# A change to a kernel

A Trainium2 kernel in raw Bass. Each change is traced through the code before it is run; then its result is given, and at the end why.

## The inputs

From the reference program:

~~~python
D_MODEL = 1024
BATCH = 1
SEQ = 1024
DEPTH = 1
DEC_BATCH = 8
DEC_SEQ = 8
PAST_LEN = 8192
PAGE_SIZE = 128
N_BRANCH = 4
W_BR = D_MODEL // 2
POOL_WINDOWS = (2, 4, 8, 16)
N_POOL_GROUPS = 4
POOL_GW = W_BR // N_POOL_GROUPS
POOL_PREV = max(POOL_WINDOWS) - 1
SCONV_K = 3
CCONV_K = 31
CHUNK = 128
N_SGU_GROUPS = 4
SGU_GW = W_BR // N_SGU_GROUPS
N_MEM = 256
N_XHEADS = 4
XHEAD_DIM = D_MODEL // N_XHEADS
D_FF = 4 * D_MODEL
EPS = 1e-6
SPLIT_POINTS = (W_BR, 2 * W_BR, 3 * W_BR, 4 * W_BR, 6 * W_BR, 8 * W_BR)
PROJ_W = 8 * W_BR + N_BRANCH * D_MODEL
kernel_name = 'gated_parallel_pool_conv_sgu_conformer_decoder_step'
~~~

The reference program's inputs, by name, type and shape:

~~~text
x_prompt: float32 [1, 1024, 1024]
x_sample: float32 [8, 8, 1024]
state_pool: float32 [1, 8, 15, 512]
state_sconv: float32 [1, 8, 2, 512]
state_cconv: float32 [1, 8, 30, 512]
cache_mem_k: float32 [1, 8, 256, 4, 256]
cache_mem_v: float32 [1, 8, 256, 4, 256]
mem_prompt: float32 [1, 256, 1024]
norm_mix_g: float32 [1, 1024]
w_in: float32 [1, 1024, 8192]
pool_w: float32 [1, 4, 128, 128]
pool_scale: float32 [1, 512]
sconv_w: float32 [1, 3, 512]
sgu_ln_g: float32 [1, 512]
sgu_ln_b: float32 [1, 512]
sgu_w: float32 [1, 4, 128, 128]
sgu_b: float32 [1, 4, 128]
cconv_w: float32 [1, 31, 512]
cconv_b: float32 [1, 512]
cconv_ln_g: float32 [1, 512]
cconv_ln_b: float32 [1, 512]
w_branch: float32 [1, 4, 512, 1024]
b_gate: float32 [1, 4, 1024]
w_mix_out: float32 [1, 1024, 1024]
norm_x_g: float32 [1, 1024]
norm_mem_g: float32 [1, 1024]
w_xq: float32 [1, 1024, 1024]
w_xk: float32 [1, 1024, 1024]
w_xv: float32 [1, 1024, 1024]
w_xo: float32 [1, 1024, 1024]
norm_ffn_g: float32 [1, 1024]
w_ff1: float32 [1, 1024, 4096]
w_ff2: float32 [1, 4096, 1024]
norm_f_g: float32 [1024]
~~~

## The kernel

This version passes the check below. Parts that the changes do not touch are left out, as marked.

~~~python
from contextlib import ExitStack
import numpy as np
import concourse.bass as bass
from concourse import mybir
F32 = mybir.dt.float32
F32R = mybir.dt.float32r
ALU = mybir.AluOpType
ACT = mybir.ActivationFunctionType
AX_X = mybir.AxisListType.X
P = 128
D_MODEL = 1024
SEQ = 1024
DEC_B, DEC_L = 8, 8
N_SAMPLE = DEC_B * DEC_L
T = SEQ + N_SAMPLE
W_BR = 512
KT = D_MODEL // P
CT = W_BR // P
N_MEM = 256
MT = N_MEM // P
HEADS = 4
HEAD_DIM = D_MODEL // HEADS
D_FF = 4 * D_MODEL
EPS = 1e-6
POOL_H, SCONV_H, CCONV_H = 15, 2, 30
SCONV_K, CCONV_K = 3, 31
TOK_TILES = [(i * P, min(P, T - i * P)) for i in range(9)]
CW = 364
CHUNKS = [(0, CW), (CW, CW), (2 * CW, T - 2 * CW)]
TAIL = SEQ - 2 * CW
VA_CCW, VA_SCW, VA_PSC, VA_CCB, VA_LNG, VA_LNB, VA_N = 0, 31, 34, 35, 36, 37, 38
VB_MIX, VB_X, VB_FFN, VB_MEM, VB_GATE, VB_N = 0, 2, 4, 6, 8, 16
TILE = T * 4
REGION = KT * TILE
EXT_D = CCONV_H + SEQ + DEC_B * (CCONV_H + DEC_L)
# ... lines 36 to 42 left out
S_A = S_CU + 12
S_B = S_A + 4
S_GATE = S_B + 12
S_MIX = S_GATE + 48
S_Q = S_MIX + 8
S_XO = S_Q + 8
S_FF = S_XO + 8
S_END = S_FF + 64
N_P0 = 0
N_CV = N_P0 + 9
N_D = N_CV + 4
N_CU = N_D + 8
N_A = N_CU + 8
# ... lines 56 to 64 stand in the diff
N_XO = N_Q + 8
N_FF = N_XO + 8
# ... lines 67 to 78 stand in the diff
        self.eng, self.sem, self.n, self.i, self.per = eng, sem, 0, None, 0
    def link(self, ins):
        self.n += 1
        ins.then_inc(self.sem, 1)
        self.eng.wait_ge(self.sem, self.n if self.i is None else self.i * self.per + self.n)
# ... lines 84 to 93 left out
def _build(nc, a, o, scratch, ctx):
    base = nc.sbuf_base + (-nc.sbuf_base) % 32
    def at(name, shape, offset, dt=F32):
        return nc.alloc_sbuf_tensor_at(name, shape, dt, offset=base + offset)
    def S(name):
        return ctx.enter_context(nc.semaphore(name))
    Q = [REGION * i for i in range(5)]
# ... lines 101 to 107 left out
    tmp = [at(f"tmp{i}", [P, T], o_t + i * TILE) for i in range(3)]
    ident = at("ident", [P, P], o_c)
# ... lines 110 to 112 left out
    h_hi = at("h_hi", [P, KT, T], Q[0], F32R)
    h_lo = at("h_lo", [P, KT, T], Q[1], F32R)
    x_res = at("x_res", [P, KT, T], Q[0])
    xs_hi = at("xs_hi", [P, KT, T], Q[1], F32R)
    xs_lo = at("xs_lo", [P, KT, T], Q[2], F32R)
# ... lines 118 to 120 left out
    mv_hi = at("mv_hi", [P, KT, T], Q[3], F32R)
    mv_lo = at("mv_lo", [P, KT, T], Q[4], F32R)
    slots_d = at("slots_d", [P, 5, EXT_D], R1)
# ... lines 124 to 157 left out
    vec_raw = at("vec_raw", [VA_N + VB_N, W_BR], o_t + 2048)
# ... lines 159 to 168 left out
    kt_hi = at("kt_hi", [P, KT, N_MEM], Q[1] + 32768, F32R)
    kt_lo = at("kt_lo", [P, KT, N_MEM], Q[1] + 40960, F32R)
# ... lines 171 to 180 left out
    y_tok = at("y_tok", [P, 9, D_MODEL], Q[1])
    gf = at("gf", [P, D_MODEL], Q[1] + 36864)
    junk = at("junk", [P, 2, D_MODEL], Q[1] + 40960)
    fst = at("fst", [P, 3, 9], Q[1] + 49152)
# ... lines 185 to 190 stand in the diff
        return [ap[:, 0:2 * CW].rearrange("p (c n) -> p c n", c=2), ap[:, 2 * CW:T]]
    def pspans(n):
        s = pset(n)
        return [s[:, 0:2, 0:CW], s[:, 2, 0:T - 2 * CW]]
# ... lines 195 to 216 left out
    ready = [S("acc0_ready"), S("acc1_ready")]
    drained = [S("acc0_drained"), S("acc1_drained")]
    aux_ready, aux_drained = S("aux_ready"), S("aux_drained")
    w_in_dram = [S("w_raw0"), S("w_raw1")]
    w_hi_done, w_split, w_begun = S("w_hi_done"), S("w_split"), S("w_begun")
# ... lines 222 to 224 left out
    setup_in, vec_in, bd_in, ws_masked = S("setup_in"), S("vec_in"), S("bd_in"), S("ws_masked")
# ... lines 226 to 236 left out
    dn_mean, dn_sq, dn_acc, dn_var, dn_std, dn_rstd, dn_y, dn_out = (
        S("dn_mean"), S("dn_sq"), S("dn_acc"), S("dn_var"), S("dn_std"), S("dn_rstd"), S("dn_y"), S("dn_out"))
    stage_in, br_hi_done, br_lo_done = S("stage_in"), S("br_hi_done"), S("br_lo_done")
    gated, mv_hi_done, mv_lo_done = S("gated"), S("mv_hi_done"), S("mv_lo_done")
    xres_in = [S(f"xres_in{i}") for i in range(4)]
# ... lines 242 to 247 stand in the diff
    sc_ready, mx_ready, e_ready, rs_ready, p_ready, pt_ready, pt_hi_done, pt_lo_done, pv_ready, o_hi, o_lo = (
        S("sc_ready"), S("mx_ready"), S("e_ready"), S("rs_ready"), S("p_ready"), S("pt_ready"), S("pt_hi_done"),
        S("pt_lo_done"), S("pv_ready"), S("o_hi"), S("o_lo"))
    qm_ready, ks_t, ks_done, ss_ready, ss_used = S("qm_ready"), S("ks_t"), S("ks_done"), S("ss_ready"), S("ss_used")
    sm_mx, sm_e, sm_p, sm_t, sm_pt, so_ready, so_copied, so_t, so_hi, so_lo = (
        S("sm_mx"), S("sm_e"), S("sm_p"), S("sm_t"), S("sm_pt"), S("so_ready"), S("so_copied"), S("so_t"),
# ... lines 254 to 261 stand in the diff
    w_in = a["w_in"][0].rearrange("(k p) n -> p k n", p=P)
    w_branch = a["w_branch"][0].rearrange("b (k p) n -> b p k n", p=P)
    w_sq = {k: a[k][0].rearrange("(k p) n -> p k n", p=P) for k in ("w_mix_out", "w_xq", "w_xk", "w_xv", "w_xo", "w_ff1")}
    w_ff2 = a["w_ff2"][0].rearrange("(c k p) n -> c p k n", p=P, k=KT)
# ... lines 266 to 274 left out
    def hsplit(t):
        if t < 9:
            t0, tw = TOK_TILES[t]
# ... lines 278 to 280 left out
    def scaled_tile(t):
        if t < 9:
            return drained[(N_P0 + t) % 2], (N_P0 + t) // 2 + 1
        return aux_drained, AUX[f"m{t - 9}"] + 1
# ... lines 285 to 295 left out
    def _(sp):
        def slab(z, src, i=None, per=0, kts=KT):
            if i is not None or z >= 2:
                sp.wait_ge(w_split, 2 * (z - 1) if i is None else i * (2 * per) + 2 * (z - 1))
            dst = w_raw[:, z % 2, :].rearrange("p (k n) -> p k n", k=kts)
# ... lines 301 to 311 left out
        def load(dst, src):
            sp.dma_start(dst, src, allow_slow_non_contiguous=True).then_inc(setup_in, 16)
# ... lines 314 to 328 left out
        for ct in range(CT):
# ... lines 330 to 333 left out
        for ct in range(CT):
# ... lines 335 to 338 left out
        for ct in range(CT):
            slab(S_A + ct, w_in[:, :, (IN_A + ct) * P:(IN_A + ct + 1) * P])
        for ct in range(CT):
# ... lines 342 to 367 left out
        sp.wait_ge(ready[n % 2], n // 2 + 1)
# ... lines 369 to 373 left out
        def kv_load(n):
            if n < 2:
                src = kv_dram[n]
            else:
                name = "cache_mem_k" if n < 10 else "cache_mem_v"
# ... lines 379 to 388 stand in the diff
            if n == 4:
                sp.wait_ge(pv_ready, 16)
            elif n == 5:
                sp.wait_ge(at_vl, 1)
            elif n < 14:
                sp.wait_ge(ks_t, n - 5)
            else:
                sp.wait_ge(so_ready, n - 13)
            kv_load(n)
        square(S_XO, w_sq["w_xo"], 2, 8)
        for c in range(4):
            square(S_FF + 16 * c, w_sq["w_ff1"][:, :, c * D_MODEL:(c + 1) * D_MODEL], 0, 8)
            square(S_FF + 16 * c + 8, w_ff2[c], 0, 8)
        n = N_FF + 16 * 3 + 7
# ... lines 403 to 409 stand in the diff
            sp.wait_ge(y_out[j], 16 * len(range(j, 9, 4)))
    @block.gpsimd
    def _(pool):
        chain = Chain(pool, pool_step)
# ... lines 414 to 427 left out
        nc.gpsimd.affine_select(out=bd_raw[:, :, :], in_=bd_raw[:, :, :], compare_op=ALU.is_ge, fill=0.0, base=0,
                                pattern=[[0, HEADS], [-1, N_SAMPLE]], channel_multiplier=1).then_inc(ws_masked, 1)
        def split(z, i=None):
            pool.wait_ge(w_in_dram[z % 2], 16 * (z // 2 + 1) if i is None else i * 16 + 16 * (z // 2 + 1))
            if i is not None:
                pool.wait_ge(w_begun, i * 2 + z)
# ... lines 434 to 454 left out
    def _(pe):
        tr = nc.tensor.transpose
        mmul = nc.tensor.matmul
        def take(n, i=None, per=0):
            if i is None:
                if n >= 2:
                    pe.wait_ge(drained[n % 2], n // 2)
            else:
                pe.wait_ge(drained[n % 2], i * (per // 2) + n // 2)
        def take_aux(name):
            if AUX[name] > 0:
                pe.wait_ge(aux_drained, AUX[name])
        def terms(slot, ofs, r_hi, r_lo):
            wh, wl = w_hi[:, slot, ofs:ofs + P], w_lo[:, slot, ofs:ofs + P]
            return ((wh, r_hi), (wh, r_lo), (wl, r_hi))
        def wait_half(z, half, i=None, per_z=0):
# ... lines 471 to 477 stand in the diff
            for kt in range(kts):
                if wait_slab and kt in (0, kts // 2):
                    wait_half(z, int(kt > 0), i, per_z)
                if arrive is not None:
                    pe.wait_ge(arrive[0], arrive[1] + kt + 1)
                o0 = kt * P if ofs is None else ofs(kt)
                for e, (w, r) in enumerate(terms(z % 2, o0, r_hi, r_lo)):
                    for c, (c0, cw) in enumerate(CHUNKS):
                        mm = mmul(acc[:, c, 0:cw], w, r[:, kt, c0:c0 + cw],
                                  start=(kt == 0 and e == 0), stop=(kt == kts - 1 and e == 2))
# ... lines 488 to 493 stand in the diff
                    for work in between[kt]:
                        work()
        def ones_sum(n, tiles, wait):
            take(n)
# ... lines 498 to 502 left out
            mm.then_inc(ready[n % 2], 1)
        def square_sum(name, n, count):
            take_aux(name)
            pe.wait_ge(sumsq, count)
            for c in range(3):
                dst = PS[:, 6 + c, :] if c < 2 else pset(n)[:, 2, CW:CW + N_SAMPLE]
# ... lines 509 to 512 left out
            mm.then_inc(ready[n % 2], 1)
        def kv_group(name, z, quarter):
# ... lines 515 to 517 left out
            for kk in range(2):
                wait_half(z, kk)
                kt = 2 * quarter + kk
# ... lines 521 to 545 left out
        def v_sample(g):
            take_aux(f"v{g}b")
            tr(PS[0:N_SAMPLE, 6, 0:P], vring[:, g % 2, SEQ:T], ident[:, :]).then_inc(aux_ready, 1)
# ... lines 549 to 566 left out
        for t in range(9):
            normalised(t)
            if t == 0:
                pe.wait_ge(vec_in, VECTORS)
                nv = VA_N + VB_N
# ... lines 572 to 578 stand in the diff
                    tr(PS[:, 6, g * P:(g + 1) * P], ws_raw[:, g, :], ident[:, :])
# ... lines 580 to 586 stand in the diff
                    tr(PS[:, 6, ct * 120:(ct + 1) * 120], pl_raw[:, ct * P:(ct + 1) * P], ident[0:120, 0:120])
                    mm = tr(PS[:, 7, ct * 16:(ct + 1) * 16], sc_raw[:, ct * P:(ct + 1) * P], ident[0:16, 0:16])
                mm.then_inc(aux_ready, 1)
        def conv_states():
# ... lines 591 to 600 left out
        for g in range(HEADS):
            between = token_major(g) if g else {
# ... lines 603 to 605 left out
        for ct in range(CT):
            for j in range(2):
                product(N_D + 2 * ct + j, S_D + 4 * ct + 2 * j, h_hi, h_lo,
                        between=token_major(HEADS) if ct == 0 and j == 0 else None)
                kv_group(f"K{ct // 2}", S_D + 4 * ct + 2 * j + 1, 2 * (ct % 2) + j)
        for g in range(HEADS):
# ... lines 612 to 622 left out
            mmul(acc[:, SEQ:T], v_tok[0:N_SAMPLE, 8, g * P:(g + 1) * P], bd_t[:, g, :],
                 start=True, stop=True).then_inc(ready[n % 2], 1)
        def pool_map(g):
# ... lines 626 to 630 left out
            mm.then_inc(ready[n % 2], 1)
        for g in range(CT):
            product(N_A_IN[g], S_A + g, h_hi, h_lo)
            if g >= 1:
                pool_map(g - 1)
        for ct in range(CT):
            product(N_B_H[ct], S_B + 3 * ct, h_hi, h_lo)
# ... lines 638 to 646 stand in the diff
        tails("tail_b", SCONV_H, 3 * CT)
        for q in range(4):
            bh, bl = br_hi[q % 2], br_lo[q % 2]
            with pe.Fori(0, 2) as i:
                for pair in range(2):
# ... lines 652 to 656 left out
                    for j in range(2):
                        product(n + 2 + j, z + 2, bh, bl, i, 8, 6, kts=CT,
                                ofs=lambda kt, j=j: (2 * kt + j) * P, wait_slab=(j == 0))
        def products(n0, z0, m0, m1, r_hi, r_lo):
            with pe.Fori(0, (m1 - m0) // 2) as i:
                for j in range(2):
                    product(n0 + m0 + j, z0 + m0 + j, r_hi, r_lo, i, 2, 2)
        product(N_MIX, S_MIX, mv_hi, mv_lo, arrive=(mv_lo_done, 0))
        product(N_MIX + 1, S_MIX + 1, mv_hi, mv_lo)
        products(N_MIX, S_MIX, 2, 8, mv_hi, mv_lo)
# ... lines 667 to 676 stand in the diff
                pe.wait_ge(at_kl, g - 1)
# ... lines 678 to 686 stand in the diff
            h, tk = u // 8, u % 8
            if u >= 4:
                pe.wait_ge(e_ready, u - 3)
            for dt in range(2):
# ... lines 691 to 697 left out
        def attend(G):
            h = G // 2
            pe.wait_ge(pt_lo_done, 4 * G + 4)
            pe.wait_ge(at_vl, 1)
            if G >= 1:
                pe.wait_ge(o_lo, 2 * G)
# ... lines 704 to 734 left out
        for b in range(DEC_B):
# ... lines 736 to 738 left out
                pe.wait_ge(ks_a, b)
                pe.wait_ge(ks_d, b)
            for kt in range(KT):
                for mt in range(MT):
# ... lines 743 to 752 stand in the diff
        for j in range(2 * HEADS):
            mm = tr(PS[:, 0, j * N_SAMPLE:(j + 1) * N_SAMPLE], p_s[:, j * P:(j + 1) * P],
                    ident[0:N_SAMPLE, 0:N_SAMPLE])
        mm.then_inc(sm_t, 1)
# ... lines 757 to 770 left out
        for kt in range(KT):
# ... lines 772 to 789 left out
        def y_prompt_rows(m):
            n = N_FF + 16 * 3 + 8 + m
            take_aux(f"y{m}a")
            pe.wait_ge(drained[n % 2], n // 2 + 1)
            for t in range(8):
                mm = tr(flat(PS[:, 6:8, :])[:, t * P:(t + 1) * P], x_res[:, m, t * P:(t + 1) * P], ident[:, :])
            mm.then_inc(aux_ready, 1)
# ... lines 797 to 810 stand in the diff
        def copy(out, in_, **kw):
            return nc.scalar.activation(out, in_, ACT.Copy, **kw)
        def wait_ready(n, i=None, per=0):
            act.wait_ge(ready[n % 2], n // 2 + 1 if i is None else i * (per // 2) + n // 2 + 1)
# ... lines 815 to 817 left out
                ins = nc.scalar.activation(d, s, func, **kw)
            ins.then_inc(drained[n % 2], 1)
        def load(dst, src, sem):
            act.dma_start(dst, src, allow_slow_non_contiguous=True).then_inc(sem, 16)
# ... lines 822 to 834 stand in the diff
            if t >= 2:
                act.wait_ge(sq_done, t - 1)
            nc.scalar.activation(vring[0:h, t % 2, 0:1024], xring[0:h, t % 4, :], ACT.Square,
                                 accum_out=ss[0:h, t:t + 1]).then_inc(sq_done, 1)
        def token_root(t):
            h = x_height(t)
            act.wait_ge(var_done, t + 1)
            nc.scalar.activation(ss[0:h, t:t + 1], ss[0:h, t:t + 1], ACT.Sqrt).then_inc(std_done, 1)
        def token_hi(t):
            act.wait_ge(*scaled_tile(t))
            hi, lo = hsplit(t)
            copy(hi, fbuf[:, t % 2, 0:KT * x_height(t)].rearrange("p (k n) -> p k n", k=KT)).then_inc(hhi_done, 1)
        act.wait_ge(zeros_ready, 1)
# ... lines 848 to 853 stand in the diff
                token_hi(s_ - 3)
            if s_ == 1:
                act.wait_ge(aux_ready, AUX["vec"] + 1)
                nv = VA_N + VB_N
# ... lines 858 to 868 stand in the diff
                for dst, name in ((ln_g, "sgu_ln_g"), (ln_b, "sgu_ln_b")):
                    load(dst[:, :], a[name].broadcast_to([P, W_BR]), late_in)
        load(o["new_pool_sample"][0][:, 0:POOL_H - DEC_L, :], a["state_pool"][0][:, DEC_L:, :], state_out)
        load(o["new_cconv_sample"][0][:, 0:CCONV_H - DEC_L, :], a["state_cconv"][0][:, DEC_L:, :], state_out)
        act.wait_ge(hlo_done, 11)
        act.wait_ge(aux_ready, AUX["cc"] + 1)
# ... lines 875 to 878 left out
        ins.then_inc(aux_drained, 1)
        def x_out(t):
            act.wait_ge(aux_ready, AUX[f"x{t}"] + 1)
            ring_free(t)
            t0, tw = TOK_TILES[t]
            copy(oring[:, t % 2, 0:KT * tw], flat(PS[:, 6:8, :])[:, 0:KT * tw]).then_inc(aux_drained, 1)
            act.wait_ge(aux_drained, AUX[f"x{t}"] + 1)
            act.dma_start(xt_dram[:, :, t0:t0 + tw].rearrange("k p t -> p k t"),
                          oring[:, t % 2, 0:KT * tw].rearrange("p (k t) -> p k t", k=KT)).then_inc(outs[t % 2], 16)
        def v_rows(g):
            act.wait_ge(aux_ready, AUX[f"v{g}a"] + 1)
            copy(v_tok[:, 0:8, g * P:(g + 1) * P],
                 flat(PS[:, 6:8, :]).rearrange("p (t c) -> p t c", t=8)).then_inc(aux_drained, 1)
            act.wait_ge(aux_ready, AUX[f"v{g}b"] + 1)
# ... lines 893 to 923 left out
        for ct in range(CT):
# ... lines 925 to 973 left out
        def stage_load(u, i=None):
# ... lines 975 to 981 left out
            else:
                act.wait_ge(br_lo_done, i * 2 + u)
                src = br_dram[k][bass.ds(i * 2 + ct, 1)].rearrange("o p t -> p (o t)")
# ... lines 985 to 993 left out
        for ct in range(CT):
# ... lines 995 to 1015 left out
        for ct in range(CT):
# ... lines 1017 to 1019 left out
            nc.scalar.activation(oring[:, k % 2, :], slots_d[:, ct, 0:T], ACT.Silu, bias=va(VA_LNB, ct),
                                 scale=va(VA_LNG, ct)).then_inc(dn_out, 1)
# ... lines 1022 to 1051 left out
        def residual_tiles(ph, n0):
            with act.Fori(0, 4) as i:
                for j in range(2):
# ... lines 1055 to 1057 left out
                    nc.scalar.activation(tmp[2][:, :], flat(x_res[:, bass.ds(i * 2 + j, 1), :]),
                                         ACT.Square).then_inc(res_sq, 1)
                    act.wait_ge(scaled, i * 2 + (8 * ph + j + 1))
                    copy(flat(xs_hi[:, bass.ds(i * 2 + j, 1), :]), tmp[1][:, :]).then_inc(xs_hi_done, 1)
        def root(ph):
            act.wait_ge(r_var, ph + 1)
            nc.scalar.activation(tmp[0][:, :], tmp[0][:, :], ACT.Sqrt).then_inc(r_std, 1)
        residual_tiles(0, N_MIX)
        root(0)
        def query_hi(m, n, i=None):
            act.wait_ge(drained[n % 2], n // 2 + 1 if i is None else i + (n // 2 + 1))
            dst = mv_hi[:, m, :] if i is None else flat(mv_hi[:, bass.ds(i * 2 + m, 1), :])
            copy(dst, tmp[1 + m % 2][:, :]).then_inc(mv_hi_done, 1)
        query_hi(0, N_Q)
        query_hi(1, N_Q + 1)
        with act.Fori(0, 3) as i:
            for j in range(2):
# ... lines 1075 to 1081 stand in the diff
        for v in range(32 + 6):
            if v < 32:
                act.wait_ge(mx_ready, v + 1)
                if v >= 4:
                    act.wait_ge(pt_ready, v - 3)
                nc.scalar.activation(probs[:, v % 4, :], PS[:, v % 4, 0:N_MEM], ACT.Exp,
                                     bias=sm[:, 4 + v % 4:5 + v % 4], scale=scale,
                                     accum_out=sm[:, 8 + v % 4:9 + v % 4]).then_inc(e_ready, 1)
            if 1 <= v <= 32:
                u = v - 1
                act.wait_ge(rs_ready, u + 1)
                copy(probs[:, u % 4, :], probs[:, u % 4, :], scale=sm[:, 12 + u % 4:13 + u % 4]).then_inc(p_ready, 1)
            if v >= 9 and v % 4 == 1:
                G = (v - 9) // 4
                h, t0 = G // 2, 512 * (G % 2)
                for dt in range(2):
                    act.wait_ge(pv_ready, 2 * G + dt + 1)
                    copy(mv_hi[:, 2 * h + dt, t0:t0 + 512], PS[:, 6 + dt, :]).then_inc(o_hi, 1)
            if 2 <= v <= 33:
                u = v - 2
                G, c0 = u // 4, (u % 4) * P
                act.wait_ge(pt_ready, u + 1)
                if G >= 2:
                    act.wait_ge(pv_ready, 2 * (G - 1))
# ... lines 1106 to 1113 left out
        for h in range(HEADS):
            nc.scalar.activation(p_s[:, h * N_MEM:(h + 1) * N_MEM], PS[0:N_SAMPLE, 4 + h, 0:N_MEM], ACT.Exp,
                                 bias=sm[0:N_SAMPLE, 20 + h:21 + h], scale=scale,
                                 accum_out=sm[0:N_SAMPLE, 24 + h:25 + h]).then_inc(sm_e, 1)
        act.wait_ge(so_ready, DEC_B)
        copy(p_s[:, :].rearrange("p (h d) -> p h d", h=HEADS), PS[0:N_SAMPLE, 4:8, 0:HEAD_DIM]).then_inc(so_copied, 1)
        act.wait_ge(so_t, 1)
        copy(mv_hi[:, :, SEQ:T], PS[:, 1, :].rearrange("p (k t) -> p k t", k=KT)).then_inc(so_hi, 1)
        residual_tiles(1, N_XO)
        root(1)
        def hidden(m, n, count, i=None):
            act.wait_ge(drained[n % 2], n // 2 + 1 if i is None else i + (n // 2 + 1))
            act.wait_ge(hid_ready, count if i is None else i * 2 + count)
            nc.scalar.activation(tmp[2][:, :], tmp[1][:, :], ACT.Square).then_inc(relu_done, 1)
            act.wait_ge(relu_done, count + 1 if i is None else i * 2 + (count + 1))
            dst = mv_hi[:, m, :] if i is None else flat(mv_hi[:, bass.ds(i * 2 + m, 1), :])
            copy(dst, tmp[2][:, :]).then_inc(hid_hi, 1)
        for c in range(4):
            n1 = N_FF + 16 * c
            m0 = 0
            if c == 0:
                hidden(0, n1, 0)
                hidden(1, n1 + 1, 1)
                m0 = 2
# ... lines 1138 to 1144 stand in the diff
            act.wait_ge(aux_ready, AUX[f"y{m}b"] + 1)
# ... lines 1146 to 1166 stand in the diff
        link = chain.link
        v = nc.vector
        taps = [0]
        def wait_ready(n, i=None, per=0):
            dve.wait_ge(ready[n % 2], n // 2 + 1 if i is None else i * (per // 2) + n // 2 + 1)
# ... lines 1172 to 1177 left out
        def token_scaled(t):
            if t == 0:
                dve.wait_ge(aux_drained, AUX["vec"] + 1)
# ... lines 1181 to 1185 left out
            row = VB_MIX if t < 9 else VB_MEM
# ... lines 1187 to 1198 left out
        for s_ in range(11 + 2):
# ... lines 1200 to 1211 left out
        for ct in range(CT):
# ... lines 1213 to 1236 left out
        for ct in range(CT):
# ... lines 1238 to 1258 left out
            if ct < 3:
                for t in range(3 * ct, 3 * ct + 3):
                    tw = TOK_TILES[t][1]
# ... lines 1262 to 1266 left out
        for g in range(HEADS):
# ... lines 1268 to 1272 left out
            acc, dst = flat(pset(n)), oring[:, k % 2, :]
# ... lines 1274 to 1290 left out
        for g in range(CT):
# ... lines 1292 to 1295 left out
            src = e
            for lv in range(g + 1):
                s = 1 << lv
                dst = sums[:, lv % 2, :]
                lo = 2 * s - 1
                link(v.tensor_tensor(dst[:, lo:EXT_A], src[:, lo:EXT_A], src[:, lo - s:EXT_A - s], ALU.add))
                src = dst
# ... lines 1303 to 1329 left out
        for ct in range(CT):
# ... lines 1331 to 1351 left out
            if ct == 1:
                n = N_MEAN
                wait_ready(n)
                for c in range(CT):
                    for s, d in zip(pspans(n), spans(slots_d[:, c, 0:T])):
                        ins = v.scalar_tensor_tensor(out=d, in0=s, scalar=-1.0 / W_BR, in1=d, op0=ALU.mult,
                                                     op1=ALU.add)
# ... lines 1359 to 1364 stand in the diff
            for s, x_, d in zip(pspans(nb_), spans(acc), spans(oring[:, k % 2, :])):
                ins = v.tensor_tensor(d, s, x_, ALU.mult)
            ins.then_inc(drained[nb_ % 2], 1)
# ... lines 1368 to 1373 stand in the diff
                for c in range(1, CT):
# ... lines 1375 to 1391 stand in the diff
        dve.sem_inc(gated, 1)
        for q in range(4):
            with dve.Fori(0, 2) as i:
                for mm_ in range(4):
# ... lines 1396 to 1408 left out
                    else:
                        v.tensor_tensor(m_t, m_t, g_t[:, :], ALU.add).then_inc(gated, 1)
# ... lines 1411 to 1417 left out
        def residual_tiles(ph, n0, row):
            c0 = 9 * ph + 1
# ... lines 1420 to 1441 left out
        def inverse_rms(ph, n):
# ... lines 1443 to 1450 left out
            v.reciprocal(tmp[0][:, :], tmp[0][:, :]).then_inc(r_ready, 1)
# ... lines 1452 to 1456 left out
        def query(m, n, count, i=None):
            cnt = n // 2 + 1 if i is None else i + (n // 2 + 1)
            dve.wait_ge(ready[n % 2], cnt)
# ... lines 1460 to 1464 left out
            dve.wait_ge(mv_hi_done, count + 1 if i is None else i * 2 + (count + 1))
# ... lines 1466 to 1468 left out
        query(0, N_Q, KT)
        query(1, N_Q + 1, KT + 1)
        with dve.Fori(0, 3) as i:
            for j in range(2):
# ... lines 1473 to 1479 stand in the diff
                        ALU.subtract).then_inc(at_vl, 1)
        scale = HEAD_DIM ** -0.5
        def row_max(u):
            k = u % 4
            dve.wait_ge(sc_ready, u + 1)
            link(v.tensor_reduce(sm[:, k:k + 1], PS[:, k, 0:N_MEM], AX_X, ALU.max))
            v.tensor_scalar(sm[:, 4 + k:5 + k], sm[:, k:k + 1], -scale, None, ALU.mult).then_inc(mx_ready, 1)
        row_max(0)
        for w_ in range(32 + 7):
            if 1 <= w_ <= 32:
                k = (w_ - 1) % 4
                dve.wait_ge(e_ready, w_)
                v.reciprocal(sm[:, 12 + k:13 + k], sm[:, 8 + k:9 + k]).then_inc(rs_ready, 1)
            if w_ + 1 < 32:
                row_max(w_ + 1)
            if w_ >= 10 and w_ % 4 == 2:
                G = (w_ - 10) // 4
                h, t0 = G // 2, 512 * (G % 2)
                for dt in range(2):
                    dve.wait_ge(o_hi, 2 * G + dt + 1)
                    v.tensor_tensor(mv_lo[:, 2 * h + dt, t0:t0 + 512], PS[:, 6 + dt, :],
                                    mv_hi[:, 2 * h + dt, t0:t0 + 512].bitcast(F32), ALU.subtract).then_inc(o_lo, 1)
            if 3 <= w_ <= 34:
                u = w_ - 3
                G, c0 = u // 4, (u % 4) * P
# ... lines 1505 to 1553 left out
        def hidden(m, n, count, i=None):
            cnt = n // 2 + 1 if i is None else i + (n // 2 + 1)
            dve.wait_ge(ready[n % 2], cnt)
# ... lines 1557 to 1559 left out
            dve.wait_ge(hid_hi, count + 1 if i is None else i * 2 + (count + 1))
            hi = mv_hi[:, m, :] if i is None else flat(mv_hi[:, bass.ds(i * 2 + m, 1), :])
            lo = mv_lo[:, m, :] if i is None else flat(mv_lo[:, bass.ds(i * 2 + m, 1), :])
            v.tensor_tensor(lo, tmp[2][:, :], hi.bitcast(F32), ALU.subtract).then_inc(hid_ready, 1)
        for c in range(4):
# ... lines 1565 to 1573 left out
            with dve.Fori(0, 4 if c < 3 else 3) as i:
                for j in range(2):
                    n = n2 + j
                    dve.wait_ge(ready[n % 2], i + (n // 2 + 1))
                    x_f = flat(x_res[:, bass.ds(i * 2 + j, 1), :])
# ... lines 1579 to 1614 stand in the diff
        "norm_mem_g", "w_xq", "w_xk", "w_xv", "w_xo", "norm_ffn_g", "w_ff1", "w_ff2", "norm_f_g"]
_OUTS = {
    "y_prompt": (1, SEQ, D_MODEL),
    "y_sample": (DEC_B, DEC_L, D_MODEL),
# ... lines 1619 to 1638 left out
    for name, shape in _OUTS.items():
# ... lines 1640 to 1648 left out
~~~

## The check

Each version is built for the chip and then run in the instruction-level simulator with its race detector on. The run must end, and the outputs must be finite and agree with the reference within bounds. A version can fail by a data race, a semaphore race, a deadlock, NaN or inf, wrong values, a read of memory that it has not written, or a refusal by the build. The simulator fills memory that was never written with NaN and refuses most reads of bytes that still belong to an earlier tile. The race detector takes semaphore waits and drains, with what follows from them, as order. Queue order serves between TensorE's matmuls and transposes, except in the row-tile case below; on another engine it does not order a compute instruction's write after an earlier compute instruction's read, whatever the distance. It also counts as data races, when nothing orders them, two engines on one PSUM bank and 32-partition quadrant, reads included; two matmuls from different row tiles of one tiling mode into one bank and quadrant; and two Pool instructions in which different Q7 cores both read or both write the same 16 partitions, the cores being counted from each operand's start partition. A wait on an engine's compute instruction covers its earlier compute instructions. Most reads of SBUF or PSUM bytes last written under another tensor's name are refused, padding included.

## Change 1, to the kernel above

~~~diff
--- before.py
+++ after.py
@@ -56,9 +56,9 @@
 N_A_IN = [N_A, N_A + 1, N_A + 3, N_A + 5]
 N_A_MAP = [N_A + 2, N_A + 4, N_A + 6, N_A + 8]
 N_B_H = [N_A + 7, N_A + 11, N_A + 15, N_A + 19]
-N_B_C = [N_A + 9, N_A + 12, N_A + 17, N_A + 20]
+N_B_C = [N_A + 9, N_A + 12, N_A + 16, N_A + 20]
 N_B_B = [N_A + 10, N_A + 14, N_A + 18, N_A + 21]
-N_MEAN, N_VAR = N_A + 13, N_A + 16
+N_MEAN, N_VAR = N_A + 13, N_A + 17
 N_GATE = N_A + 22
 N_MIX = N_GATE + 64
 N_Q = N_MIX + 8
@@ -67,12 +67,13 @@
 AUX_ORDER = (["vec", "ws", "pl", "m0", "m1", "cc", "x0", "x1", "x2", "v0a", "v0b", "x3", "x4", "v1a", "v1b", "x5",
               "x6", "v2a", "v2b", "x7", "x8", "v3a", "v3b", "K0", "K1", "tail_d", "V0", "V1", "tail_a", "tail_b",
               "sum0", "sum1"]
-             + [f"y{m}{h}" for m in range(KT) for h in "ab"])
+             + [f"y{m}{h}" for m in range(KT - 1) for h in "ab"] + ["end"])
 AUX = {name: n for n, name in enumerate(AUX_ORDER)}
 RING_XT, RING_C, RING_A, RING_B, RING_D = 0, 9, 13, 17, 21
 RING_OF = {2: RING_C, 0: RING_A, 1: RING_B, 3: RING_D}
 Y_PARTS = [(0, 6 * P), (6 * P, 7 * P), (7 * P, 8 * P)]
-TAPS_D, TAPS_CU, TAPS_A, TAPS_B = [4, 15, 17, 17], [9, 9, 9, 7], [4, 3, 1, 0], [14, 5, 10]
+Y_GROUPS = [[0, 1], [2, 3, 4], [5, 6, 7, 8]]
+TAPS_D, TAPS_CU, TAPS_A, TAPS_B = [4, 15, 17, 17], [9, 9, 9, 7], [4, 2, 0, 0], [15, 6, 10]
 assert sum(TAPS_D + TAPS_CU + TAPS_A + TAPS_B) == CT * CCONV_K
 class Chain:
     def __init__(self, eng, sem):
@@ -185,6 +186,8 @@
     PS = ctx.enter_context(nc.psum_tensor("PS", [P, 8, 512], F32))
     def pset(n):
         return PS[:, 3 * (n % 2):3 * (n % 2) + 3, :]
+    def y_bank(G):
+        return PS[:, 6 + G, :] if G < 2 else pset(N_FF + 62)[:, 0, :]
     def flat(ap):
         return ap.rearrange("p a b -> p (a b)")
     def spans(ap):
@@ -242,6 +245,7 @@
     scaled, xs_hi_done, xs_lo_done, res_sq, sumsq = (
         S("scaled"), S("xs_hi_done"), S("xs_lo_done"), S("res_sq"), S("sumsq"))
     r_var, r_std, r_ready = S("r_var"), S("r_std"), S("r_ready")
+    xs_used = S("xs_used")
     kv_in = [S(f"kv_in{i}") for i in range(4)]
     at_t, at_kh, at_kl, at_vh, at_vl = S("at_t"), S("at_kh"), S("at_kl"), S("at_vh"), S("at_vl")
     ks_a, ks_d, hid_hi = S("ks_a"), S("ks_d"), S("hid_hi")
@@ -254,8 +258,9 @@
         S("so_hi"), S("so_lo"))
     ptm_zero = S("ptm_zero")
     relu_done, hid_ready = S("relu_done"), S("hid_ready")
-    fst_ready, fs_sq, fs_var, fs_std, fs_r, fs_gain, y_even, y_odd = (
-        S("fst_ready"), S("fs_sq"), S("fs_var"), S("fs_std"), S("fs_r"), S("fs_gain"), S("y_even"), S("y_odd"))
+    last_ready, last_added, last_rows_ready, last_copied = (S("last_ready"), S("last_added"), S("last_rows_ready"),
+                                                            S("last_copied"))
+    fst_ready, fs_sq, fs_var, fs_std, y_ready = S("fst_ready"), S("fs_sq"), S("fs_var"), S("fs_std"), S("y_ready")
     y_out = [S(f"y_out{i}") for i in range(4)]
     gf_in = S("gf_in")
     xt_dram, br_dram, kv_dram = scratch["xt"], scratch["branch"], scratch["kv"]
@@ -379,10 +384,12 @@
                 src = a[name][0, (n - 2) % 8].rearrange("m h d -> m (h d)")
             sp.dma_start(kvring[:, n % 4, :].rearrange("p (m d) -> p m d", m=MT),
                          src.rearrange("(m p) d -> p m d", p=P)).then_inc(kv_in[n % 4], 16)
-        n = N_Q + 7
-        sp.wait_ge(ready[n % 2], n // 2 + 1)
         sp.wait_ge(kv_stored, 8 * 16)
         for n in range(4):
+            if n < 3:
+                sp.wait_ge(xs_used, n + 1)
+            else:
+                sp.wait_ge(ready[(N_Q + 7) % 2], (N_Q + 7) // 2 + 1)
             kv_load(n)
         square(S_XO, w_sq["w_xo"], 0, 2)
         for n in (5, 4, *range(6, 18)):
@@ -403,7 +410,7 @@
         sp.wait_ge(ready[n % 2], n // 2 + 1)
         sp.dma_start(gf[:, :], a["norm_f_g"].unsqueeze(0).broadcast_to([P, D_MODEL])).then_inc(gf_in, 16)
         for t, (t0, tw) in enumerate(TOK_TILES):
-            sp.wait_ge((y_even, y_odd)[t % 2], t // 2 + 1)
+            sp.wait_ge(y_ready, t + 1)
             dst = o["y_prompt"][0][t0:t0 + tw, :] if t < 8 else o["y_sample"].rearrange("b l d -> (b l) d")
             sp.dma_start(dst, y_tok[0:tw, t, :]).then_inc(y_out[t % 4], 16)
         for j in range(4):
@@ -471,7 +478,7 @@
             count = 2 * z + half + 1
             pe.wait_ge(w_split, count if i is None else i * (2 * per_z) + count)
         def product(n, z, r_hi, r_lo, i=None, per_n=0, per_z=0, kts=KT, ofs=None, wait_slab=True, arrive=None,
-                    between=None, signal=True):
+                    between=None, signal=True, used=None):
             take(n, i, per_n)
             acc = pset(n)
             first = wait_slab
@@ -488,6 +495,8 @@
                         if first:
                             mm.then_inc(w_begun, 1)
                             first = False
+                if used is not None and kt % 2 == 1 and kt < kts - 1:
+                    mm.then_inc(used, 1)
                 if kt == kts - 1 and signal:
                     mm.then_inc(ready[n % 2], 1)
                 if between and kt in between:
@@ -572,7 +581,7 @@
                 for ct in range(CT):
                     mm = tr(PS[:, 6, ct * nv:(ct + 1) * nv], vec_raw[:, ct * P:(ct + 1) * P], ident[0:nv, 0:nv])
                 mm.then_inc(aux_ready, 1)
-            if t == 1:
+            if t == 3:
                 take_aux("ws")
                 pe.wait_ge(ws_masked, 2)
                 for g in range(HEADS):
@@ -580,7 +589,7 @@
                     mm = tr(PS[0:N_SAMPLE, 7, g * N_SAMPLE:(g + 1) * N_SAMPLE], bd_raw[:, g, :],
                             ident[0:N_SAMPLE, 0:N_SAMPLE])
                 mm.then_inc(aux_ready, 1)
-            if t == 3:
+            if t == 5:
                 take_aux("pl")
                 pe.wait_ge(setup_in, SETUP)
                 for ct in range(CT):
@@ -638,9 +647,9 @@
             if ct == 0:
                 pool_map(CT - 1)
                 tails("tail_a", POOL_H, 2 * CT)
+            product(N_B_C[ct], S_B + 3 * ct + 1, h_hi, h_lo)
             if ct == 2:
                 ones_sum(N_VAR, [tmp[2]], (dn_acc, CT - 1))
-            product(N_B_C[ct], S_B + 3 * ct + 1, h_hi, h_lo)
             if ct == 1:
                 ones_sum(N_MEAN, [slots_d[:, c, 0:T] for c in range(CT)], (conv_done, CT))
             product(N_B_B[ct], S_B + 3 * ct + 2, h_hi, h_lo)
@@ -667,10 +676,10 @@
         product(N_Q, S_Q, xs_hi, xs_lo, arrive=(xs_lo_done, 0), signal=False)
         square_sum("sum0", N_Q, KT + 1)
         product(N_Q + 1, S_Q + 1, xs_hi, xs_lo)
-        products(N_Q, S_Q, 2, 8, xs_hi, xs_lo)
-        for st in range(2):
-            n = N_Q + 7 - (N_Q + 7 - st) % 2
-            pe.wait_ge(drained[st], n // 2 + 1)
+        products(N_Q, S_Q, 2, 6, xs_hi, xs_lo)
+        product(N_Q + 6, S_Q + 6, xs_hi, xs_lo)
+        product(N_Q + 7, S_Q + 7, xs_hi, xs_lo, used=xs_used)
+        pe.wait_ge(aux_drained, AUX["sum0"] + 1)
         pe.wait_ge(kv_in[0], 16)
         for g in range(4):
             if g >= 2:
@@ -678,9 +687,12 @@
             for kk in range(2):
                 for mt in range(MT):
                     kt = 2 * g + kk
-                    mm = tr(PS[:, 4 + g % 2, (2 * kk + mt) * P:(2 * kk + mt + 1) * P],
+                    mm = tr(PS[:, 6 + g % 2, (2 * kk + mt) * P:(2 * kk + mt + 1) * P],
                             kvring[:, 0, mt * D_MODEL + kt * P:mt * D_MODEL + (kt + 1) * P], ident[:, :])
             mm.then_inc(at_t, 1)
+        for st in range(2):
+            n = N_Q + 7 - (N_Q + 7 - st) % 2
+            pe.wait_ge(drained[st], n // 2 + 1)
         pe.wait_ge(at_kl, 4)
         pe.wait_ge(mv_lo_done, 2 * KT)
         def score(u):
@@ -743,10 +755,10 @@
                     mm = tr(PS[:, kt // 2, (2 * (kt % 2) + mt) * P:(2 * (kt % 2) + mt + 1) * P],
                             kvring[:, n % 4, mt * D_MODEL + kt * P:mt * D_MODEL + (kt + 1) * P], ident[:, :])
             mm.then_inc(ks_t, 1)
-            if b == 0:
+            if b == 1:
                 pe.wait_ge(o_lo, 16)
                 pe.wait_ge(pt_lo_done, 32)
-            else:
+            if b >= 1:
                 sample_scores(b - 1)
         sample_scores(DEC_B - 1)
         pe.wait_ge(sm_p, 1)
@@ -797,14 +809,42 @@
         def y_sample_rows(m):
             take_aux(f"y{m}b")
             tr(PS[0:N_SAMPLE, 6, 0:P], x_res[:, m, SEQ:T], ident[:, :]).then_inc(aux_ready, 1)
-        for m in range(2, KT):
+        for m in range(2, KT - 1):
             between = {1: [lambda: y_prompt_rows(m - 1)], 4: [lambda: y_sample_rows(m - 1)]}
             if m == 2:
                 between = {1: [lambda: y_prompt_rows(0)], 3: [lambda: y_sample_rows(0)],
                            5: [lambda: y_prompt_rows(1)], 7: [lambda: y_sample_rows(1)]}
             product(N_FF + 56 + m, S_FF + 56 + m, mv_hi, mv_lo, between=between)
-        y_prompt_rows(KT - 1)
-        y_sample_rows(KT - 1)
+        def last_rows(G):
+            pe.wait_ge(last_added, G + 1)
+            for t in Y_GROUPS[G]:
+                t0, tw = TOK_TILES[t]
+                c0 = (t - Y_GROUPS[G][0]) * P
+                mm = tr(y_bank(G)[0:tw, c0:c0 + P], x_res[:, KT - 1, t0:t0 + tw], ident[:, :])
+            mm.then_inc(last_rows_ready, 1)
+        n, z = N_FF + 63, S_FF + 63
+        take(n)
+        for c, (c0, cw) in enumerate(CHUNKS):
+            for kt in range(KT):
+                if c == 0 and kt in (0, KT // 2):
+                    wait_half(z, int(kt > 0))
+                for e, (w, r) in enumerate(terms(z % 2, kt * P, mv_hi, mv_lo)):
+                    mm = mmul(pset(n)[:, c, 0:cw], w, r[:, kt, c0:c0 + cw],
+                              start=(kt == 0 and e == 0), stop=(kt == KT - 1 and e == 2))
+                    if c == 0 and kt == 0 and e == 0:
+                        mm.then_inc(w_begun, 1)
+                if kt == KT - 1:
+                    mm.then_inc(last_ready, 1)
+                if c == 0 and kt == 3:
+                    y_prompt_rows(KT - 2)
+                if c == 0 and kt == 7:
+                    y_sample_rows(KT - 2)
+                if c == 1 and kt == 3:
+                    take_aux("end")
+                    last_rows(0)
+            if c == 2:
+                last_rows(1)
+        last_rows(2)
     @block.scalar
     def _(act):
         chain = Chain(act, act_step)
@@ -822,13 +862,16 @@
         def ring_free(k):
             if k >= 2:
                 act.wait_ge(outs[k % 2], 16 * (k // 2))
-        for name, row in (("cconv_w", VA_CCW), ("sconv_w", VA_SCW)):
-            load(vec_raw[row:row + a[name].shape[1], :], a[name][0], vec_in)
-        for name, row in (("pool_scale", VA_PSC), ("cconv_b", VA_CCB), ("cconv_ln_g", VA_LNG), ("cconv_ln_b", VA_LNB)):
-            load(vec_raw[row:row + 1, :], a[name], vec_in)
-        for name, row in (("norm_mix_g", VB_MIX), ("norm_x_g", VB_X), ("norm_ffn_g", VB_FFN), ("norm_mem_g", VB_MEM)):
-            load(vec_raw[VA_N + row:VA_N + row + 2, :], a[name].rearrange("o (r c) -> (o r) c", r=2), vec_in)
-        load(vec_raw[VA_N + VB_GATE:VA_N + VB_N, :], a["b_gate"][0].rearrange("b (r c) -> (b r) c", r=2), vec_in)
+        vectors = [(vec_raw[row:row + a[name].shape[1], :], a[name][0])
+                   for name, row in (("cconv_w", VA_CCW), ("sconv_w", VA_SCW))]
+        vectors += [(vec_raw[row:row + 1, :], a[name]) for name, row in (
+            ("pool_scale", VA_PSC), ("cconv_b", VA_CCB), ("cconv_ln_g", VA_LNG), ("cconv_ln_b", VA_LNB))]
+        vectors += [(vec_raw[VA_N + row:VA_N + row + 2, :], a[name].rearrange("o (r c) -> (o r) c", r=2))
+                    for name, row in (("norm_mix_g", VB_MIX), ("norm_x_g", VB_X), ("norm_ffn_g", VB_FFN),
+                                      ("norm_mem_g", VB_MEM))]
+        vectors += [(vec_raw[VA_N + VB_GATE:VA_N + VB_N, :], a["b_gate"][0].rearrange("b (r c) -> (b r) c", r=2))]
+        for dst, src in vectors[:4]:
+            load(dst, src, vec_in)
         def token_square(t):
             h = x_height(t)
             act.wait_ge(x_in[t % 4], 16 * (t // 4 + 1))
@@ -848,6 +891,9 @@
         for s_ in range(11 + 3):
             if s_ < 11:
                 token_square(s_)
+            if s_ == 0:
+                for dst, src in vectors[4:]:
+                    load(dst, src, vec_in)
             if 1 <= s_ <= 11:
                 token_root(s_ - 1)
             if s_ >= 3:
@@ -858,11 +904,11 @@
                 tables = PS[:, 6, 0:CT * nv].rearrange("p (c r) -> p r c", c=CT)
                 copy(vec_a[:, :].rearrange("p (r c) -> p r c", c=CT), tables[:, 0:VA_N, :])
                 copy(vec_b[:, :].rearrange("p (r c) -> p r c", c=CT), tables[:, VA_N:nv, :]).then_inc(aux_drained, 1)
-            if s_ == 4:
+            if s_ == 6:
                 act.wait_ge(aux_ready, AUX["ws"] + 1)
                 copy(flat(ws_t[:, :, :]), PS[:, 6, :])
                 copy(flat(bd_t[:, :, :]), PS[0:N_SAMPLE, 7, 0:HEADS * N_SAMPLE]).then_inc(aux_drained, 1)
-            if s_ == 6:
+            if s_ == 8:
                 act.wait_ge(aux_ready, AUX["pl"] + 1)
                 copy(flat(st_pool[:, :, :]), PS[:, 6, 0:CT * 120])
                 copy(flat(st_sc[:, :, :]), PS[:, 7, 0:CT * 16]).then_inc(aux_drained, 1)
@@ -1075,7 +1121,7 @@
                 query_hi(2 + j, N_Q + 2 + j, i)
         for g in range(4):
             act.wait_ge(at_t, g + 1)
-            copy(flat(kt_hi[:, 2 * g:2 * g + 2, :]), PS[:, 4 + g % 2, :]).then_inc(at_kh, 1)
+            copy(flat(kt_hi[:, 2 * g:2 * g + 2, :]), PS[:, 6 + g % 2, :]).then_inc(at_kh, 1)
         act.wait_ge(kv_in[1], 16)
         copy(flat(v_hi[:, :, :]), kvring[:, 1, :]).then_inc(at_vh, 1)
         scale = HEAD_DIM ** -0.5
@@ -1138,7 +1184,16 @@
             with act.Fori(0, (8 - m0) // 2) as i:
                 for j in range(2):
                     hidden(m0 + j, n1 + m0 + j, 8 * c + m0 + j, i)
-        for m in range(KT):
+        act.wait_ge(fst_ready, 1)
+        def y_squares(part, tiles):
+            f0, f1 = Y_PARTS[part]
+            for t in tiles:
+                tw, k = TOK_TILES[t][1], 9 * part + t
+                if k >= 2:
+                    act.wait_ge(fs_sq, k - 1)
+                nc.scalar.activation(junk[0:tw, k % 2, f0:f1], y_tok[0:tw, t, f0:f1], ACT.Square,
+                                     accum_out=fst[0:tw, part, t:t + 1]).then_inc(fs_sq, 1)
+        for m in range(KT - 1):
             act.wait_ge(aux_ready, AUX[f"y{m}a"] + 1)
             copy(y_tok[:, 0:8, m * P:(m + 1) * P],
                  flat(PS[:, 6:8, :]).rearrange("p (t c) -> p t c", t=8)).then_inc(aux_drained, 1)
@@ -1146,21 +1201,22 @@
             copy(y_tok[0:N_SAMPLE, 8, m * P:(m + 1) * P], PS[0:N_SAMPLE, 6, 0:P]).then_inc(aux_drained, 1)
             if m >= KT - 3:
                 act.wait_ge(aux_drained, AUX[f"y{m}b"] + 1)
-                part = m - (KT - 3)
-                f0, f1 = Y_PARTS[part]
-                act.wait_ge(fst_ready, 1)
-                for t, (t0, tw) in enumerate(TOK_TILES):
-                    k = 9 * part + t
-                    if k >= 2:
-                        act.wait_ge(fs_sq, k - 1)
-                    nc.scalar.activation(junk[0:tw, k % 2, f0:f1], y_tok[0:tw, t, f0:f1], ACT.Square,
-                                         accum_out=fst[0:tw, part, t:t + 1]).then_inc(fs_sq, 1)
-        act.wait_ge(fs_var, 1)
-        nc.scalar.activation(fst[:, 0, :], fst[:, 0, :], ACT.Sqrt).then_inc(fs_std, 1)
-        act.wait_ge(fs_r, 1)
-        for t in range(1, 9, 2):
-            act.wait_ge(fs_gain, 3)
-            copy(y_tok[:, t, :], y_tok[:, t, :], scale=fst[:, 0, t:t + 1]).then_inc(y_odd, 1)
+                y_squares(m - (KT - 3), range(9))
+        m = KT - 1
+        for G, tiles in enumerate(Y_GROUPS):
+            act.wait_ge(last_rows_ready, G + 1)
+            whole = [t for t in tiles if t < 8]
+            ins = copy(y_tok[:, whole[0]:whole[-1] + 1, m * P:(m + 1) * P],
+                       y_bank(G)[:, 0:len(whole) * P].rearrange("p (t c) -> p t c", c=P))
+            if 8 in tiles:
+                c0 = len(whole) * P
+                ins = copy(y_tok[0:N_SAMPLE, 8, m * P:(m + 1) * P], y_bank(G)[0:N_SAMPLE, c0:c0 + P])
+            ins.then_inc(last_copied, 1)
+            act.wait_ge(last_copied, G + 1)
+            y_squares(2, tiles)
+            act.wait_ge(fs_var, G + 1)
+            f = fst[:, 0, tiles[0]:tiles[-1] + 1]
+            nc.scalar.activation(f, f, ACT.Sqrt).then_inc(fs_std, 1)
     @block.vector
     def _(dve):
         chain = Chain(dve, dve_step)
@@ -1359,6 +1415,14 @@
                 ins.then_inc(drained[n % 2], 1)
                 dve.wait_ge(drained[n % 2], n // 2 + 1)
                 dve.sem_inc(dn_mean, 1)
+            if ct == 2:
+                n = N_VAR
+                wait_ready(n)
+                for s, d in zip(pspans(n), spans(tmp[2])):
+                    ins = v.tensor_scalar(d, s, 1.0 / W_BR, EPS, ALU.mult, ALU.add)
+                ins.then_inc(drained[n % 2], 1)
+                dve.wait_ge(drained[n % 2], n // 2 + 1)
+                dve.sem_inc(dn_var, 1)
             k = RING_B + ct
             dve.wait_ge(outs[k % 2], 16 * (k // 2))
             wait_ready(nb_)
@@ -1368,6 +1432,11 @@
             dve.wait_ge(drained[nb_ % 2], nb_ // 2 + 1)
             dve.sem_inc(ring_full, 1)
             stage_lo(ct)
+            if ct == 2:
+                dve.wait_ge(dn_std, 1)
+                link(v.reciprocal(tmp[2][:, :], tmp[2][:, :]))
+                for c in range(CT):
+                    v.tensor_tensor(slots_d[:, c, 0:T], slots_d[:, c, 0:T], tmp[2][:, :], ALU.mult).then_inc(dn_y, 1)
             if ct == 0:
                 conv_taps(TAPS_B[2])
             if ct == 1:
@@ -1375,17 +1444,6 @@
                     dve.wait_ge(dn_sq, c + 1)
                     v.tensor_tensor(tmp[2][:, :], tmp[2][:, :], tmp[0][:, :], ALU.add).then_inc(dn_acc, 1)
                     dve.wait_ge(dn_acc, c)
-                n = N_VAR
-                wait_ready(n)
-                for s, d in zip(pspans(n), spans(tmp[2])):
-                    ins = v.tensor_scalar(d, s, 1.0 / W_BR, EPS, ALU.mult, ALU.add)
-                ins.then_inc(drained[n % 2], 1)
-                dve.wait_ge(drained[n % 2], n // 2 + 1)
-                dve.sem_inc(dn_var, 1)
-                dve.wait_ge(dn_std, 1)
-                link(v.reciprocal(tmp[2][:, :], tmp[2][:, :]))
-                for c in range(CT):
-                    v.tensor_tensor(slots_d[:, c, 0:T], slots_d[:, c, 0:T], tmp[2][:, :], ALU.mult).then_inc(dn_y, 1)
         assert taps[0] == CT * CCONV_K
         for j in range(2):
             dve.wait_ge(outs[j], 16 * len(range(j, 25, 2)))
@@ -1473,7 +1531,7 @@
                 query(2 + j, N_Q + 2 + j, KT + 2 + j, i)
         for g in range(4):
             dve.wait_ge(at_kh, g + 1)
-            v.tensor_tensor(flat(kt_lo[:, 2 * g:2 * g + 2, :]), PS[:, 4 + g % 2, :],
+            v.tensor_tensor(flat(kt_lo[:, 2 * g:2 * g + 2, :]), PS[:, 6 + g % 2, :],
                             flat(kt_hi[:, 2 * g:2 * g + 2, :]).bitcast(F32), ALU.subtract).then_inc(at_kl, 1)
         dve.wait_ge(at_vh, 1)
         v.tensor_tensor(flat(v_lo[:, :, :]), kvring[:, 1, :], flat(v_hi[:, :, :]).bitcast(F32),
@@ -1579,36 +1637,38 @@
                     for s, d in zip(pspans(n), spans(x_f)):
                         ins = v.tensor_tensor(d, s, d, ALU.add)
                     ins.then_inc(drained[n % 2], 1)
-        def gain_part(part):
-            f0, f1 = Y_PARTS[part]
-            dve.wait_ge(fs_sq, 9 * part + 9)
-            for tw, t0, t1 in ((P, 0, 8), (N_SAMPLE, 8, 9)):
-                y_ = y_tok[0:tw, t0:t1, f0:f1]
-                ins = v.tensor_tensor(y_, y_, gf[0:tw, f0:f1].unsqueeze(1).broadcast_to([tw, t1 - t0, f1 - f0]),
-                                      ALU.mult)
-            ins.then_inc(fs_gain, 1)
         dve.wait_ge(gf_in, 16)
         v.memset(fst[:, :, :], 1.0).then_inc(fst_ready, 1)
-        for m in (6, 7):
-            n = N_FF + 56 + m
-            wait_ready(n)
-            for s, d in zip(pspans(n), spans(x_res[:, m, :])):
-                ins = v.tensor_tensor(d, s, d, ALU.add)
-            ins.then_inc(drained[n % 2], 1)
-            gain_part(m - 6)
-        dve.wait_ge(fs_sq, 27)
-        link(v.tensor_tensor(fst[:, 0, :], fst[:, 0, :], fst[:, 1, :], ALU.add))
-        link(v.tensor_tensor(fst[:, 0, :], fst[:, 0, :], fst[:, 2, :], ALU.add))
-        v.tensor_scalar(fst[:, 0, :], fst[:, 0, :], 1.0 / D_MODEL, EPS, ALU.mult, ALU.add).then_inc(fs_var, 1)
-        gain_part(2)
-        dve.wait_ge(fs_std, 1)
-        v.reciprocal(fst[:, 0, :], fst[:, 0, :]).then_inc(fs_r, 1)
-        dve.wait_ge(fs_r, 1)
-        dve.wait_ge(fs_gain, 3)
-        for t in range(0, 9, 2):
-            tw = TOK_TILES[t][1]
-            v.tensor_scalar(y_tok[0:tw, t, :], y_tok[0:tw, t, :], fst[0:tw, 0, t:t + 1], None,
-                            ALU.mult).then_inc(y_even, 1)
+        n = N_FF + 62
+        wait_ready(n)
+        for s, d in zip(pspans(n), spans(x_res[:, KT - 2, :])):
+            ins = v.tensor_tensor(d, s, d, ALU.add)
+        ins.then_inc(drained[n % 2], 1)
+        def add_last(c):
+            c0, cw = CHUNKS[c]
+            dve.wait_ge(last_ready, c + 1)
+            x_ = x_res[:, KT - 1, c0:c0 + cw]
+            v.tensor_tensor(x_, pset(N_FF + 63)[:, c, 0:cw], x_, ALU.add).then_inc(last_added, 1)
+        def y_norm(G):
+            tiles = Y_GROUPS[G]
+            dve.wait_ge(fs_sq, 18 + tiles[-1] + 1)
+            f = [fst[:, part, tiles[0]:tiles[-1] + 1] for part in range(3)]
+            link(v.tensor_tensor(f[0], f[0], f[1], ALU.add))
+            link(v.tensor_tensor(f[0], f[0], f[2], ALU.add))
+            v.tensor_scalar(f[0], f[0], 1.0 / D_MODEL, EPS, ALU.mult, ALU.add).then_inc(fs_var, 1)
+            dve.wait_ge(fs_std, G + 1)
+            link(v.reciprocal(f[0], f[0]))
+            for t in tiles:
+                tw = TOK_TILES[t][1]
+                y_ = y_tok[0:tw, t, :]
+                v.scalar_tensor_tensor(out=y_, in0=y_, scalar=fst[0:tw, 0, t:t + 1], in1=gf[0:tw, :],
+                                       op0=ALU.mult, op1=ALU.mult).then_inc(y_ready, 1)
+        add_last(0)
+        add_last(1)
+        y_norm(0)
+        add_last(2)
+        y_norm(1)
+        y_norm(2)
 _INS = ["x_prompt", "x_sample", "state_pool", "state_sconv", "state_cconv", "cache_mem_k", "cache_mem_v",
         "mem_prompt", "norm_mix_g", "w_in", "pool_w", "pool_scale", "sconv_w", "sgu_ln_g", "sgu_ln_b", "sgu_w",
         "sgu_b", "cconv_w", "cconv_b", "cconv_ln_g", "cconv_ln_b", "w_branch", "b_gate", "w_mix_out", "norm_x_g",
~~~

### Trace

1. The diff, hunk by hunk.
- N_B_C[2] becomes N_A+16 and N_VAR N_A+17.
- AUX_ORDER loses y7a/y7b and gains "end"; Y_GROUPS is new; TAPS_A and TAPS_B change.
- y_bank(G) names banks 6, 7 and pset(N_FF+62)[0].
- New semaphores are xs_used, last_ready, last_added, last_rows_ready, last_copied and y_ready.
- SP kv_load 0..2 waits on xs_used, and output waits on y_ready.
- PE: product gets `used`; ws/pl transposes move to t=3/5; B_C and VAR swap; the K transposes move to banks 6/7; the o_lo wait moves to b==1; the last product is chunk-major.
- ACT: the vector loads split 4+7; ws/pl copies move to s_=6/8; kt_hi reads banks 6/7; the final-norm code is regrouped, with `act.wait_ge(fst_ready, 1)` moved.
- DVE: VAR work moves to ct==2; kt_lo reads 6/7; add_last and y_norm replace gain_part.

2. Numbering and taps. At ct=2, PE issues B_H=N_A+15, B_C=+16, VAR=+17, B_B=+18, which is increasing and alternates sets. MEAN stays +13 at ct=1 between +12 and +14. Taps: 53+34+6+31=124=4*31. The assert holds. dn_acc reaches 3 at the end of DVE's ct=1, before ones_sum at ct=2 needs it. Where ACT takes dn_var lies in left-out lines, so nothing is claimed about it.

3. ws/pl. PE at t=3 takes "ws" (aux_drained>=1, from vec at s_=1). ACT copies it at s_=6, after token_hi(3), which needs only tile 3. PE at t=5 takes "pl" (aux_drained>=2). ACT copies it at s_=8. m0 needs 3, given at s_=8. Could ACT wait on PE and PE on ACT here? ACT at s_=6 needs root(5), and PE reaches normalised(5) without pl, so the lag of three steps is the old one.

4. Vector loads. The 11 loads are 2+4+4+1; four come before and seven after token_square(0), which waits only for x_in[0]. PE waits for VECTORS in total after normalised(0). ACT issues all seven without needing the vec transposes, so this closes.

5. xs_used. `kt % 2 == 1 and kt < kts - 1` gives kt=1,3,5, three increments; SP wants 1,2,3 and then ready for slot 3. A slot is 8192 bytes and an xs tile 4352; two tiles make 8704, four 17408, six 26112, against slot ends 8192, 16384, 24576. The base of kvring is left out; with a base at Q[1] the sizes fit. The increment sits on the last matmul of a kt, and the Trainium skill says matmuls complete in program order, so earlier reads are covered.

6. K transposes in banks 6/7. sum0 occupied them; `pe.wait_ge(aux_drained, AUX["sum0"] + 1)` precedes. At g=2 bank 6 is rewritten after at_kl>=1, at g=3 bank 7 after at_kl>=2. attend(0) writes 6/7 after at_kl>=4. The split products 2..5, 6, 7 keep all eight n values, with products(…,2,6) making two trips. No bank conflict here.

7. b==1. The transposes of b=1 write banks 0..3 after ks_a>=1 and ks_d>=1. sample_scores(0) still runs after o_lo>=16 and pt_lo_done>=32. The visible uses stay ordered.

8. Last product banks. N_FF=139, so N_FF+62=201 uses banks 3..5 and N_FF+63=202 banks 0..2. y_bank(2)=bank 3 is free once y_prompt_rows(6) has waited for drained[1]>=101. y_bank(0) and y_bank(1) follow take_aux("end"), which includes y6b. add_last(c) reads after last_ready c+1, and last_rows(0) covers tokens 0..255 < 364. G=1 covers 256..639 < 728, and G=2 ends at 1088. The chunk spans are covered by the matching additions.

9. ACT's moved wait. The new order is `act.wait_ge(fst_ready, 1)`, then `for m in range(KT - 1): act.wait_ge(aux_ready, AUX[f"y{m}a"] + 1)` with the copies. The old order took fst_ready inside `if m >= KT - 3`, that is, from m=5. Who increments it? Only DVE: `v.memset(fst[:, :, :], 1.0).then_inc(fst_ready, 1)`, after `with dve.Fori(0, 4 if c < 3 else 3)` for c=3, and after gf_in. That loop waits `ready[n % 2]` for `i + (n // 2 + 1)`: three trips of two, products N_FF+56 to N_FF+61. So fst_ready needs products 58..61 to be ready.

10. Can PE finish product N_FF+58 while ACT is held? For m=2, `between` is {1: y_prompt_rows(0), 3: y_sample_rows(0), 5: y_prompt_rows(1), 7: y_sample_rows(1)}. At kt=1, y_prompt_rows(0) takes y0a, already free after sum1, and waits for product 56 drained, which DVE does on trip i=0. It raises aux_ready. At kt=3, y_sample_rows(0) runs `take_aux("y0b")`: aux_drained>=AUX["y0b"], which needs the y0a copy. That copy is ACT's, behind fst_ready. PE stops at kt=3 of product 58. The last matmul of kt=7, which increments ready, is not issued.

11. The cycle: ACT waits for fst_ready, DVE at i=1 waits for ready of product 58, PE waits for aux_drained from ACT. Could another line raise aux_drained past AUX["y0b"]? The y copies are ACT's alone, and sum1's drain gives only AUX["y0a"]. Could DVE reach the memset early? Its queue is in order and the memset is printed after the loop. The circle stays shut. SP's gf load waits for product 55 only and does not open it.

12. Remaining tail. y_norm(G) waits for fs_sq 18+tiles[-1]+1, and ACT's squares for group G are all issued before its fs_var wait, so that part is consistent. y_ready counts nine tiles in order. The vector operands are all SBUF there.

13. Weighing: steps 2 to 8 find no certain fault in the printed lines. Steps 9 to 11 give a three-engine circle that no schedule avoids, during the third ff2 product of the last chunk. The expected first failure is a run that stops with PE, ACT and DVE waiting on each other.

Verdict before the run: it deadlocks (chance of passing: 3 in 100).

### Result

The version deadlocked.

~~~text
DeadlockException: Deadlock detected!
simulate(): machine quiescent with 41 timeline(s) still parked — deadlock:
  core 0 I-11828: parked on SemWait { wait: SyncWait { sync_type: semaphore, id: 220, ant_name: Some("fst_ready"), wait_mode: sem_ge_imm, wait_value: Some(1), wait_reg: None }, receive_overhead_ns: 4 }
  core 0 I-14290: parked on SemWait { wait: SyncWait { sync_type: semaphore, id: 109, ant_name: Some("w_split"), wait_mode: sem_ge_reg, wait_value: None, wait_reg: Some("SP_tmp_828") }, receive_overhead_ns: 0 }
  core 0 I-14475: parked on SemWait { wait: SyncWait { sync_type: semaphore, id: 101, ant_name: Some("acc1_ready"), wait_mode: sem_ge_reg, wait_value: None, wait_reg: Some("DVE_tmp_14135") }, receive_overhead_ns: 11 }
  core 0 I-959: parked on SemWait { wait: SyncWait { sync_type: semaphore, id: 110, ant_name: Some("w_begun"), wait_mode: sem_ge_reg, wait_value: None, wait_reg: Some("Pool_tmp_956") }, receive_overhead_ns: 35 }
  core 0 I-9859: parked on SemWait { wait: SyncWait { sync_type: semaphore, id: 105, ant_name: Some("aux_drained"), wait_mode: sem_ge_imm, wait_value: Some(33), wait_reg: None }, receive_overhead_ns: 29 }
[cut]
~~~

## Trying a fix

Steps 9 to 11 found this fault. I-11828 is ACT's hoisted wait for `fst_ready` >= 1. I-9859 wants `aux_drained` >= 33, which is AUX["y0b"]. I-14475 is DVE's wait on `acc1_ready`, the set of product N_FF + 58. ACT must copy rows 0 to 4 before taking `fst_ready`.

~~~diff
--- before.py
+++ after.py
@@ -1185,5 +1185,4 @@
                 for j in range(2):
                     hidden(m0 + j, n1 + m0 + j, 8 * c + m0 + j, i)
-        act.wait_ge(fst_ready, 1)
         def y_squares(part, tiles):
             f0, f1 = Y_PARTS[part]
@@ -1202,4 +1201,5 @@
             if m >= KT - 3:
                 act.wait_ge(aux_drained, AUX[f"y{m}b"] + 1)
+                act.wait_ge(fst_ready, 1)
                 y_squares(m - (KT - 3), range(9))
         m = KT - 1
~~~

ACT now drains the copies through m = 5 before it needs `fst_ready`. By then product N_FF + 61 is finished, so DVE can end its loop and reach the memset. Every accumulator write to `fst` still follows the wait. The remaining risk is the new tail, which has not run: the counts 20, 23 and 27 of `fs_sq`, the bank reuse and the chunk additions all agree on paper, so a pass is likely. Chance of passing: 89 in 100.

The patched version passed the check.

The pass confirms that moving the wait opens the circle; the patched version was not run on a chip. The patch cures the fault and gives up only the hoisted wait. "ACT must copy rows 0 to 4" asks slightly too much: product N_FF + 61 needs the copies through y4a, not y4b. Moving DVE's `gf_in` wait ahead of its last `Fori` for c = 3 would not serve. SP issues the `gf` load only after the slab of product N_FF + 63, whose `w_split` wait needs slab S_FF + 61 split. Pool waits for `w_begun` before that split, so product N_FF + 60 must have begun, and its `take` needs product N_FF + 58 drained by that same loop.

## Why change 1 failed

The rule comes from the code: each engine's stream runs in order, so semaphore waits that form a cycle never end. Before the change, `fst_ready` was taken inside `if m >= KT - 3`, after the y5b copy had drained, and by then PE needed nothing more from ACT to finish product N_FF+61. A chip would hang as well; the Trainium skill, "Debugging Trainium Hangs", lists unsatisfiable waits as a cause. That was not run.

The trace in hindsight. The verdict before the run was right, and steps 9 to 11 decided it. One clause of step 11 is false: SP's `gf` load does not wait for product 55 only, because it also stands in SP's queue behind the last slab loads and their `w_split` waits. The failing run shows SP parked on `w_split`. The circle is shut either way. Step 5's slot placement rested on a left-out `kvring` base, step 6's use of banks 6/7 by attend on left-out lines, and step 2 set aside ACT's use of `dn_var`. The failing run did not settle step 12. The patched version keeps these edits, and its pass leaves the checker no objection to them. No second fault showed.

To carry over. When a wait is moved ahead of other work on its engine, find the instructions that raise its semaphore. Trace backwards whether they, or anything earlier in their queues, need that work, directly or through waits on other engines.
